# A change to a kernel

A Trainium2 kernel in Tile for eight cores. Each change is traced through the code before it is run; then its result is given, and at the end why.

## The inputs

From the reference program:

~~~python
D_MODEL = 1024
BATCH = 1
SEQ = 1024
DEPTH = 1
HEAD_DIM = 64
NSA_HEADS = 4
NSA_KV_HEADS = 1
NSA_GROUP = NSA_HEADS // NSA_KV_HEADS
CMP_BLOCK = 32
CMP_STRIDE = 16
SEL_BLOCK = 32
SEL_TOPK = 4
WINDOW = 512
FORCE_SCORE = 1.0e4
S5_WIDTH = 256
S5_GROUP = 16
S5_GROUPS = S5_WIDTH // S5_GROUP
S5_STATE = 64
SB_HEADS = 4
D_FF = 2048
CONV_WIDTH = 3
Q_BLOCK = 128
NORM_EPS = 1e-6
NEG_INF = -1e30
N_BRANCHES = 3
NSA_Q = NSA_HEADS * HEAD_DIM
NSA_KV = NSA_KV_HEADS * HEAD_DIM
SB_WIDTH = SB_HEADS * HEAD_DIM
OFF_NSA_Q = 0
OFF_CMP = OFF_NSA_Q + NSA_Q
OFF_SEL = OFF_CMP + 2 * NSA_KV
OFF_WIN = OFF_SEL + 2 * NSA_KV
OFF_NSA_G = OFF_WIN + 2 * NSA_KV
OFF_S5 = OFF_NSA_G + NSA_HEADS * 3
OFF_SB = OFF_S5 + S5_WIDTH
OFF_MG = OFF_SB + 3 * SB_WIDTH
IN_COLS = OFF_MG + N_BRANCHES * D_MODEL
kernel_name = 'hybrid_nsa_s5_stickbreak_convffn'
~~~

The reference program's inputs, by name, type and shape, before any split over the cores:

~~~text
x: bfloat16 [1, 1024, 1024]
norm_mix: bfloat16 [1, 1024]
w_in: bfloat16 [1, 1024, 4748]
nsa_q_gain: bfloat16 [1, 64]
nsa_k_gain: bfloat16 [1, 3, 64]
cmp_pe: bfloat16 [1, 32, 64]
cmp_wk: bfloat16 [1, 1, 32, 64, 64]
cmp_wv: bfloat16 [1, 1, 32, 64, 64]
s5_a_re: bfloat16 [1, 16, 64]
s5_a_im: bfloat16 [1, 16, 64]
s5_log_dt: bfloat16 [1, 16]
s5_b_re: bfloat16 [1, 16, 64, 16]
s5_b_im: bfloat16 [1, 16, 64, 16]
s5_c_re: bfloat16 [1, 16, 16, 64]
s5_c_im: bfloat16 [1, 16, 16, 64]
s5_d: bfloat16 [1, 16, 16]
s5_w_glu: bfloat16 [1, 256, 256]
w_br_nsa: bfloat16 [1, 256, 1024]
w_br_s5: bfloat16 [1, 256, 1024]
w_br_sb: bfloat16 [1, 256, 1024]
w_out: bfloat16 [1, 1024, 1024]
norm_ffn: bfloat16 [1, 1024]
w_up: bfloat16 [1, 1024, 4096]
conv_w: bfloat16 [1, 3, 4096]
conv_b: bfloat16 [1, 4096]
w_down: bfloat16 [1, 2048, 1024]
~~~

## The kernel

This version passes the check below. Parts that the changes do not touch are left out, as marked.

~~~python
import math
import numpy as np
import ml_dtypes
import concourse.bass as bass
import concourse.tile as tile
from concourse import mybir
from concourse.kernels.custom_comms.mesh import tile_mesh_allgather_device, tile_mesh_alltoall_device
F32 = mybir.dt.float32
BF = mybir.dt.bfloat16
AF = mybir.ActivationFunctionType
OP = mybir.AluOpType
AX = mybir.AxisListType
NEG = -1e30
GROUPS = [list(range(8))]
MAGIC = 12582912.0
EPS = 1e-6
SLOPES = [2.0 ** (-2.0 * (i + 1)) for i in range(4)]
PAY = 102
def input_shard_spec():
    g = (None, ("core_a", "core_b", "hbm"), None)
    g4 = (None, ("core_a", "core_b", "hbm"), None, None)
    return {
        "s5_a_re": g, "s5_a_im": g, "s5_log_dt": (None, ("core_a", "core_b", "hbm")),
        "s5_b_re": g4, "s5_b_im": g4, "s5_c_re": g4, "s5_c_im": g4, "s5_d": g,
    }
def _tables():
# ... lines 27 to 68 left out
    qw[2] = qw[3] = np.repeat(SLOPES, 128)
    ident = np.eye(128, dtype=np.float32)
    key = np.arange(128)
    mown_s = np.where((key[None, :] <= q[:, None]) & (key[None, :] // 32 == q[:, None] // 32), 0.0, NEG)
# ... lines 73 to 79 left out
        for p_ in range(128):
            rpl[p_, r, 32 * r + p_ % 32] = 1.0
    shift = np.zeros((128, 130), np.float32)
    shift[np.arange(128), np.arange(128) + 2] = 2.0
    cb = np.concatenate([ident, mown_s, mown_w, mw0, ones, bones, tri, -ones,
                         rpl.reshape(128, 512), shift], axis=1)
    cf = np.zeros((128, 128 + 2 + 262 + 5), np.float32)
    cf[:, 0:128] = ident
    cf[:64, 128] = 1.0
    cf[64:, 129] = 1.0
# ... lines 90 to 93 left out
def kernel(tc, ins, outs):
    nc = tc.nc
    V, S, G, T = nc.vector, nc.scalar, nc.gpsimd, nc.tensor
# ... lines 97 to 105 left out
    d_cf = nc.inline_tensor(cfc, name="cfc")
    from contextlib import ExitStack
    with ExitStack() as es:
        cp = es.enter_context(tc.tile_pool(name="const", bufs=1))
        wst = es.enter_context(tc.tile_pool(name="wst", bufs=5))
        pp = es.enter_context(tc.tile_pool(name="psum", bufs=7, space=bass.MemoryType.PSUM))
        pacc = es.enter_context(tc.tile_pool(name="pacc", bufs=1, space=bass.MemoryType.PSUM))
        def chunk(shape, name):
            return wst.tile(shape, BF, name=name, tag="w")
        def ps(shape, dt=F32, name="ps"):
            return pp.tile(shape, dt, name=name, tag="ps")
        cur = {}
        KEEP = {"cb", "ptf", "gT", "cwT", "hTw", "epst", "onef", "xo", "xh", "Gt", "send", "recv", "oaT"}
        def c1(shape, dt=F32, name=None, tag=None):
            return (cp if name in KEEP else cur["c"]).tile(shape, dt, name=name, **({"tag": tag} if tag else {}))
        def w1(shape, dt=F32, name=None, bufs=None):
            return cur["w"].tile(shape, dt, name=name, tag=name, **({"bufs": bufs} if bufs else {}))
        done = set()
        def need(*names):
            while not all(n in done for n in names):
                yield
        def weave(*gens):
            gens = list(gens)
            while gens:
                for g in list(gens):
                    try:
                        next(g)
                    except StopIteration:
                        gens.remove(g)
        pending, loaded = [], []
        def after(later, earlier, sync=False):
            tc.add_manual_dep(later.ins, earlier.ins.name, mybir.DependencyInfo(
                mybir.DependencyClass.Sync if sync else mybir.DependencyClass.NoSync, mybir.DependencyReason.DATA), reason="order")
        def act(out, in_, func, **kw):
            i = S.activation(out, in_, func, **kw)
            after(i, loaded[-1])
            pending.append(i)
        def table(set_name):
            ld = S.preload_act_table_set(set_name)
            for i in pending + loaded[-1:]:
                after(ld, i)
            pending.clear()
            loaded.append(ld)
        mix = ExitStack()
        cur["c"] = mix.enter_context(tc.tile_pool(name="mix", bufs=1))
        cur["w"] = mix.enter_context(tc.tile_pool(name="mixw", bufs=2))
# ... lines 152 to 154 left out
        cf = c1([128, cfc.shape[1]], F32, "cf")
        nrm = c1([16, 128], BF, "nrm")
        xn = chunk([128, 8, 1024], "xn")
        wraw = chunk([128, 8, 896], "wraw")
        wKC = c1([128, 8, 128], BF, "wKC", tag="t1")
        wK = c1([128, 8, 128], BF, "wK", tag="t2")
        wVU = c1([128, 8, 96], BF, "wVU")
        s5p = c1([128, 3], BF, "s5p")
        s5b = c1([128, 2, 16], BF, "s5b")
# ... lines 164 to 170 left out
        table("natural_log_exp_and_others")
        S.dma_start(out=nrm[0:8, :], in_=ins["norm_mix"][0].rearrange("(k p) -> k p", p=128))
        S.dma_start(out=nrm[8:16, :], in_=ins["norm_ffn"][0].rearrange("(k p) -> k p", p=128))
        S.dma_start(out=s5p[:, 0:1], in_=ins["s5_a_re"][0].rearrange("g p -> (g p)").unsqueeze(1))
        S.dma_start(out=s5p[:, 1:2], in_=ins["s5_a_im"][0].rearrange("g p -> (g p)").unsqueeze(1))
        for g in range(2):
            S.dma_start(out=s5p[64 * g:64 * g + 64, 2:3], in_=ins["s5_log_dt"][0:1, g:g + 1].to_broadcast([64, 1]))
        nc.sync.dma_start(out=cb[:, 0:128], in_=d_cb[:, 0:128])
        for tb in range(8):
            nc.sync.dma_start(out=xn[:, tb, :], in_=x[0, 128 * tb:128 * tb + 128, :])
            if tb == 1:
                nc.sync.dma_start(out=cf[:], in_=d_cf[:, :])
            if tb == 4:
                nc.sync.dma_start(out=wraw[:, :, 256:320], in_=wr[:, :, 256:320])
        nc.sync.dma_start(out=wraw[:, :, 0:256], in_=wr[:, :, 0:256])
        nc.sync.dma_start(out=wraw[:, :, 320:652], in_=wr[:, :, 320:652])
        nc.sync.dma_start(out=cb[:, 128:], in_=d_cb[:, 128:])
        ident = cb[:, 0:128]
        ident4 = ident.unsqueeze(1).to_broadcast([128, 4, 128])
        mown_s, mown_w, mw0 = cb[:, 128:256], cb[:, 256:384], cb[:, 384:512]
        ones, bones, tri, nones = cb[:, 512:640], cb[:, 640:768], cb[:, 768:896], cb[:, 896:1024]
        rpl = cb[:, 1024:1536].rearrange("p (r c) -> p r c", r=4)
        shift = cb[:, 1536:1666]
        identf = cf[:, 0:128]
        nc.sync.dma_start(out=wraw[:, :, 768:832], in_=wr[:, :, bass.ds(908 + hd, 64)])
        nc.sync.dma_start(out=wraw[:, :, 832:896], in_=wr[:, :, bass.ds(1164 + hd, 64)])
        nc.sync.dma_start(out=wraw[:, :, 704:768], in_=wr[:, :, bass.ds(1420 + hd, 64)])
        nc.sync.dma_start(out=wVU[:, :, 64:96], in_=wr[:, :, bass.ds(652 + 32 * pid, 32)])
        G.dma_start(out=s5b[:, 0, :], in_=ins["s5_b_re"][0].rearrange("g p c -> (g p) c"))
        G.dma_start(out=s5b[:, 1, :], in_=ins["s5_b_im"][0].rearrange("g p c -> (g p) c"))
        G.dma_start(out=s5cn[:, 0, :], in_=ins["s5_c_re"][0].rearrange("g c p -> (g c) p"))
        G.dma_start(out=s5cn[:, 1, :], in_=ins["s5_c_im"][0].rearrange("g c p -> (g c) p"))
        for t_ in range(4):
            G.dma_start(out=s5d[32 * t_:32 * t_ + 32, :], in_=ins["s5_d"][0].rearrange("g c -> (g c)").unsqueeze(1))
        G.dma_start(out=g3[:, 0, :], in_=ins["nsa_q_gain"][0:1, :].to_broadcast([128, 64]))
        G.dma_start(out=g3[:, 1:4, :].rearrange("p j d -> p (j d)"),
                    in_=ins["nsa_k_gain"][0].rearrange("j d -> (j d)").unsqueeze(0).to_broadcast([128, 192]))
# ... lines 208 to 238 left out
        VV = c1([128, 12, 2, 65], BF, "VV")
# ... lines 240 to 256 left out
        wglu = wbrg[:, 6:8].rearrange("p a (b e) -> p (a b) e", e=256)
        for t_ in range(4):
            nc.sync.dma_start(out=wglu[32 * t_:32 * t_ + 32], in_=ins["s5_w_glu"][0].rearrange("(r c) e -> c r e", c=32))
        for b, nme in enumerate(("w_br_nsa", "w_br_s5", "w_br_sb")):
            nc.sync.dma_start(out=wbr[:, b], in_=ins[nme][0].rearrange("(k p) c -> p k c", p=128))
        wup = []
        wupr = ins["w_up"][0].rearrange("(k p) (v c) -> p k v c", p=128, v=2)
        def rsq(out, in_, scale, p=128):
            act(out, in_, AF.Ln, bias=epst[0:p, :], scale=scale)
            act(out, out, AF.Exp, scale=-0.5)
        gT = c1([128, 16], F32, "gT")
        cwT = c1([128, 128], F32, "cwT")
        peT = c1([64, 32], BF, "peT")
        gq = c1([128, 3, 64], F32, "gq")
        peT3 = c1([128, 16], BF, "peT3")
        hT = c1([128, 8, 1024], BF, "hT", tag="hT")
        ss = c1([128, 8], F32, "ss")
        rs = c1([128, 8], F32, "rs")
        R = c1([128, 1024], F32, "R")
        U = c1([128, 256], BF, "U")
        shared = {}
        gb = gT[:, 0:8].unsqueeze(2)
        def transposes(hf):
            for k2 in range(4):
                p_ = ps([128, 2, 512], BF)
                for b in range(4):
                    for kk in range(2):
                        T.transpose(p_[:, kk, 128 * b:128 * b + 128], xn[:, 4 * hf + b, 128 * (2 * k2 + kk):128 * (2 * k2 + kk) + 128], ident)
                dst = hT[:, 2 * k2:2 * k2 + 2, 512 * hf:512 * hf + 512]
                if k2 % 2 == 0:
                    S.copy(dst, p_[:])
                else:
                    V.tensor_copy(dst, p_[:])
        def stats(tb, on_act):
            if on_act:
                jk = w1([128, 1024], BF, "sbe")
                S.activation(jk[:], xn[:, tb], AF.Square, accum_out=ss[:, tb:tb + 1])
            else:
                jk = w1([128, 1024], BF, "kct")
                V.scalar_tensor_tensor(jk[:], xn[:, tb], 1.0, xn[:, tb], OP.mult, OP.mult, accum_out=ss[:, tb:tb + 1])
        for tb in range(2):
            stats(tb, tb % 2 == 0)
        sf = c1([128, 3], F32, "sf")
        V.tensor_copy(sf[:], s5p[:])
        are, aim = sf[:, 0:1], sf[:, 1:2]
        act(sf[:, 2:3], sf[:, 2:3], AF.Exp)
        zz = c1([128, 2], F32, "zz")
        V.tensor_scalar(zz[:], sf[:, 0:2], sf[:, 2:3], None, OP.mult)
        turn = c1([128, 1], F32, "turn")
        tr = c1([128, 1], F32, "tr")
        V.tensor_scalar(turn[:], zz[:, 1:2], 1.0 / (2 * math.pi), None, OP.mult)
        V.tensor_scalar(tr[:], turn[:], MAGIC, MAGIC, OP.add, OP.subtract)
        V.tensor_tensor(turn[:], turn[:], tr[:], OP.subtract)
        ph = c1([128, 2, 262], F32, "ph")
        V.tensor_scalar(ph[:, 0], cf[:, 130:392], turn[:], None, OP.mult)
        V.tensor_scalar(ph[:, 1], ph[:, 0], 0.25, None, OP.add)
        for i in range(2):
            rr = w1([128, 262], F32, "f512", bufs=1)
            V.tensor_scalar(rr[:], ph[:, i], MAGIC, MAGIC, OP.add, OP.subtract)
            V.tensor_tensor(ph[:, i], ph[:, i], rr[:], OP.subtract)
        E = c1([128, 5], F32, "E")
        act(E[:], cf[:, 392:397], AF.Exp, scale=zz[:, 0:1])
        table("trig_and_small")
        act(ph[:], ph[:], AF.Sin, scale=6.283184)
        sinT, cosT = ph[:, 0], ph[:, 1]
        table("natural_log_exp_and_others")
        for tb in range(2, 4):
            stats(tb, tb % 2 == 0)
        transposes(0)
        p_ = ps([128, 16], BF)
        T.transpose(p_[:], nrm[:], ident[0:16, 0:16])
        V.tensor_copy(gT[:], p_[:])
        for k in range(8):
            gk = gT[:, k:k + 1]
            V.tensor_scalar(wKC[:, k, 0:64], wraw[:, k, 256:320], gk, None, OP.mult)
            V.scalar_tensor_tensor(wKC[:, k, 64:128], wraw[:, k, 256:320], gk, wKC[:, k, 0:64], OP.mult, OP.subtract)
        for tb in range(4, 8):
            stats(tb, tb != 5)
        transposes(1)
        G.tensor_tensor(wK[:].rearrange("p k (a d) -> p k a d", a=2),
                        wraw[:, :, 384:640].rearrange("p k (a b d) -> p k a b d", a=2, b=2)[:, :, :, 0],
                        gb.unsqueeze(3).to_broadcast([128, 8, 2, 64]), OP.mult)
        PR = c1([128, 5], F32, "PR")
        PI = c1([128, 5], F32, "PI")
        qv = c1([128, 6], F32, "qv")
        Bb = c1([128, 2, 16], F32, "Bb")
        Cc = c1([128, 2, 16], F32, "Cc")
        D = c1([128, 2, 5, 16], F32, "D")
        W = c1([128, 2, 4, 16], F32, "W")
        t5 = c1([128, 4, 5, 16], F32, "t5")
        CA = c1([128, 2, 8, 2, 16], BF, "CA")
        BP = c1([128, 2, 7, 2, 16], BF, "BP")
        WX = c1([128, 2, 4, 2, 16], BF, "WX")
# ... lines 350 to 352 left out
        cdup = c1([32, 2, 2, 64], BF, "cdup")
        def s5_small():
            G.tensor_copy(cdup[:], s5cn[:].unsqueeze(2).to_broadcast([32, 2, 2, 64]))
            G.tensor_tensor(PR[:], E[:], cosT[:, 257:262], OP.mult)
            G.tensor_tensor(PI[:], E[:], sinT[:, 257:262], OP.mult)
            yield
            V.tensor_scalar(qv[:, 0:1], PR[:, 1:2], -1.0, None, OP.add)
            V.tensor_tensor(qv[:, 1:2], are, are, OP.mult)
            V.scalar_tensor_tensor(qv[:, 1:2], aim, aim, qv[:, 1:2], OP.mult, OP.add)
            V.reciprocal(qv[:, 1:2], qv[:, 1:2])
            yield
            V.tensor_tensor(qv[:, 2:3], qv[:, 0:1], are, OP.mult)
            V.scalar_tensor_tensor(qv[:, 2:3], PI[:, 1:2], aim, qv[:, 2:3], OP.mult, OP.add)
            V.tensor_tensor(qv[:, 3:4], qv[:, 0:1], aim, OP.mult)
            V.scalar_tensor_tensor(qv[:, 3:4], PI[:, 1:2], are, qv[:, 3:4], OP.mult, OP.subtract)
            V.tensor_scalar(qv[:, 4:6], qv[:, 2:4], qv[:, 1:2], None, OP.mult)
            yield
            bt = c1([128, 2, 16], F32, "bt")
            V.tensor_scalar(bt[:], s5b[:], qv[:, 5:6], None, OP.mult)
            V.scalar_tensor_tensor(Bb[:, 0], s5b[:, 0], qv[:, 4:5], bt[:, 1], OP.mult, OP.subtract)
            V.scalar_tensor_tensor(Bb[:, 1], s5b[:, 1], qv[:, 4:5], bt[:, 0], OP.mult, OP.add)
            yield
            p_ = ps([128, 2, 32], BF)
            for i in range(2):
                T.transpose(p_[:, i], cdup[:, i].rearrange("p a d -> p (a d)"), ident[0:32, 0:32])
            for g in range(2):
                V.tensor_copy(Cc[64 * g:64 * g + 64], p_[64 * g:64 * g + 64, :, 16 * g:16 * g + 16])
            yield
            def products(vr, vi, n):
                sh = [128, n, 16]
                a = lambda v: v[:, 0:n].unsqueeze(2).to_broadcast(sh)
                b = lambda v: v.unsqueeze(1).to_broadcast(sh)
                for j, (u_, v_) in enumerate(((PR, vr), (PI, vi), (PR, vi), (PI, vr))):
                    G.tensor_tensor(t5[:, j, 0:n], a(u_), b(v_), OP.mult)
            products(Bb[:, 0], Bb[:, 1], 4)
            G.tensor_tensor(W[:, 0], t5[:, 0, 0:4], t5[:, 1, 0:4], OP.subtract)
            G.tensor_tensor(W[:, 1], t5[:, 2, 0:4], t5[:, 3, 0:4], OP.add)
            yield
            sh4 = [128, 2, 2, 16]
            gmb = gm.unsqueeze(1).unsqueeze(3).to_broadcast(sh4)
            for t_ in range(4):
                G.tensor_tensor(WX[:, :, t_], W[:, :, 3 - t_].unsqueeze(2).to_broadcast(sh4), gmb, OP.mult)
            G.tensor_tensor(BP[:, :, 3], Bb[:].unsqueeze(2).to_broadcast(sh4), gmb, OP.mult)
            yield
            products(Cc[:, 0], Cc[:, 1], 5)
            G.tensor_tensor(D[:, 0], t5[:, 0], t5[:, 1], OP.subtract)
            V.scalar_tensor_tensor(D[:, 1], t5[:, 2], -1.0, t5[:, 3], OP.mult, OP.subtract)
            sh5 = [128, 5, 2, 16]
            for i in range(2):
                G.tensor_tensor(CA[:, i, 3:8], D[:, i].unsqueeze(2).to_broadcast(sh5),
                                gm.unsqueeze(1).unsqueeze(3).to_broadcast(sh5), OP.mult)
            done.add("s5s")
        def s5_setup():
            yield from need("K", "s5s")
            W1 = c1([128, 2, 128], BF, "W1")
            p_ = ps([128, 2, 128], BF)
            for i in range(2):
                T.transpose(p_[:, i], WX[:, i].rearrange("p t g c -> p (t g c)"), ident)
            V.tensor_copy(W1[:], p_[:])
            yield
            CAf = CA[:].rearrange("p i t g c -> p i (t g c)")
            BPf = BP[:].rearrange("p i t g c -> p i (t g c)")
            p_ = ps([128, 128])
            for t_ in range(4):
                for i in range(2):
                    o = 32 * (3 - t_)
                    T.matmul(p_[:], BPf[:, i, o:o + 128], CAf[:, i, o:o + 128], start=t_ == 0 and i == 0, stop=t_ == 3 and i == 1)
            dv = c1([128, 1], F32, "dv")
            G.tensor_copy(dv[:], s5d[:])
            TP = c1([128, 128], BF, "TP")
            V.scalar_tensor_tensor(TP[:], identf, dv[:], p_[:], OP.mult, OP.add)
            shared.update(W1=W1, CAf=CAf, TP=TP)
            done.add("s5p")
        hTw = c1([128, 8, 130], BF, "hTw")
        ppe = c1([64, 2, 64], F32, "ppe")
        hlo = c1([128, 8, 128], BF, "hlo", tag="t4")
        KC2 = c1([128, 1024], BF, "KC2")
        VCU = c1([128, 1024], BF, "VCU")
        Vsb = c1([128, 8, 2, 64], BF, "Vsb")
        QT = c1([64, 512], BF, "QT")
        KT = c1([64, 1024], BF, "KT")
        gts = c1([128, 4, 3], F32, "gts")
        def pe_terms():
            p_ = ps([64, 32], BF)
            T.transpose(p_[:], pe2[:], ident[0:32, 0:32])
            V.tensor_copy(peT[:], p_[:])
            p_ = ps([128, 16], BF)
            T.transpose(p_[:], pe3[:], ident[0:16, 0:16])
            V.tensor_copy(peT3[:], p_[:])
            p_ = ps([64, 2, 64])
            for l in range(32):
                T.matmul(p_[0:63, 0], peT[:, l:l + 1].to_broadcast([64, 63]), wk2[0:64, l], start=l == 0, stop=l == 31)
            for a in range(16):
                T.matmul(p_[0:63, 1], peT3[:, a:a + 1].to_broadcast([128, 63]), wv2[:, a], start=a == 0, stop=a == 15)
            V.tensor_copy(ppe[0:63], p_[0:63])
            yield
        def window():
            yield from need("R")
            xTw = c1([128, 8, 130], BF, "xTw", tag="t3")
            Rw = c1([128, 130], F32, "Rw")
            V.tensor_copy(xTw[:, :, 2:130], hT[:, :, bass.ds(128 * pid, 128)])
            V.tensor_copy(xTw[:, :, 0:2], hT[:, :, bass.ds(xrow, 2)])
            V.tensor_copy(Rw[:, 2:130], R[:, bass.ds(128 * pid, 128)])
            V.tensor_copy(Rw[:, 0:2], R[:, bass.ds(xrow, 2)])
            yield
            for k in range(8):
                hf_ = w1([128, 130], F32, "hf_")
                V.scalar_tensor_tensor(hf_[:], xTw[:, k], gT[:, k:k + 1], Rw[:], OP.mult, OP.mult)
                S.copy(hTw[:, k], hf_[:])
                G.tensor_tensor(hlo[:, k], hf_[:, 2:130], hTw[:, k, 2:130], OP.subtract)
                yield
            done.add("win")
            G.tensor_tensor(wraw[:, :, 768:896], wraw[:, :, 768:896], gb.to_broadcast([128, 8, 128]), OP.mult)
            G.tensor_tensor(wVU[:, :, 64:96], wVU[:, :, 64:96], gb.to_broadcast([128, 8, 32]), OP.mult)
            G.tensor_tensor(wVU[:, :, 0:64], wraw[:, :, 320:384], gb.to_broadcast([128, 8, 64]), OP.mult)
            yield
            for a in (448, 576, 704):
                G.tensor_tensor(wraw[:, :, a:a + 64], wraw[:, :, a:a + 64], gb.to_broadcast([128, 8, 64]), OP.mult)
            done.add("fold")
        def proj():
            pkc = []
            for n in range(2):
                c_ = slice(512 * n, 512 * n + 512)
                p_ = ps([128, 512])
                for k in range(8):
                    T.matmul(p_[:], wKC[:, k], hT[:, k, c_], start=k == 0, stop=k == 7)
                pkc.append(p_)
            rsq(rs[:], ss[:], 1.0 / 1024)
            for n in range(2):
                c_ = slice(512 * n, 512 * n + 512)
                p_ = ps([128, 512])
                for b in range(4):
                    T.matmul(p_[:, 128 * b:128 * b + 128], rs[:, 4 * n + b:4 * n + b + 1].to_broadcast([128, 128]), identf, start=True, stop=True)
                if n:
                    V.tensor_copy(R[:, c_], p_[:])
                else:
                    S.copy(R[:, c_], p_[:])
            done.add("R")
            yield
            for n in range(2):
                c_ = slice(512 * n, 512 * n + 512)
                p_ = pkc[n]
                t_ = w1([128, 512], F32, "kct")
                V.tensor_tensor(t_[:], p_[:], R[:, c_], OP.mult)
                S.copy(KC2[0:64, c_], t_[0:64])
                d_ = w1([128, 512], F32, "kd", bufs=1)
                V.tensor_tensor(d_[64:128, :], t_[0:64], KC2[0:64, c_], OP.subtract)
                V.tensor_tensor(KC2[64:128, c_], d_[64:128, :], t_[64:128], OP.add)
                yield
            done.add("kc")
            yield from pe_terms()
            for n in range(2):
                c_ = slice(512 * n, 512 * n + 512)
                p_ = ps([128, 512])
                for k in range(8):
                    T.matmul(p_[:], wK[:, k], hT[:, k, c_], start=k == 0, stop=k == 7)
                kt_ = w1([128, 512], F32, "kct")
                V.tensor_tensor(kt_[:], p_[:], R[:, c_], OP.mult)
                sq = w1([128, 512], BF, "sq", bufs=1)
                S.activation(sq[:], kt_[:], AF.Square)
# ... lines 513 to 515 left out
                rk = w1([128, 512], F32, "kd", bufs=1)
                rsq(rk[:], p2[:], 1.0 / 64)
                yield
                V.tensor_tensor(Ksel[0:64, c_], kt_[0:64, :], rk[0:64, :], OP.mult)
                G.tensor_tensor(Kwin[64:128, 512 + 512 * n:1024 + 512 * n], kt_[64:128, :], rk[64:128, :], OP.mult)
                yield
            V.tensor_copy(KWl[64:128, :], Kwin[64:128, bass.ds(128 * pid, 640)])
            V.tensor_copy(Kown[0:64, :], Ksel[0:64, bass.ds(128 * pid, 128)])
            V.tensor_copy(Kown[96:128, :], Ksel[96:128, bass.ds(128 * pid, 128)])
            done.add("K")
            yield
            yield from need("win")
            pq = ps([128, 268])
            for k in range(8):
                T.matmul(pq[:, 0:256], hTw[:, k, 2:130], wraw[:, k, 0:256], start=k == 0, stop=False)
            for k in range(8):
                T.matmul(pq[:, 0:256], hlo[:, k], wraw[:, k, 0:256], start=False, stop=k == 7)
            for k in range(8):
                T.matmul(pq[:, 256:268], hTw[:, k, 2:130], wraw[:, k, 640:652], start=k == 0, stop=k == 7)
            shared["pq"] = pq
            done.add("q")
            yield
            yield from need("fold")
            QTf = c1([64, 512, 2], BF, "QTf", tag="t4")
            for n in range(2):
                c_ = slice(512 * n, 512 * n + 512)
                p_ = ps([128, 512])
                for k in range(8):
                    T.matmul(p_[:], wraw[:, k, 768:896], hT[:, k, c_], start=k == 0, stop=k == 7)
                V.scalar_tensor_tensor(QTf[:, 256 * n:256 * n + 256].rearrange("p a b -> p (a b)"), p_[0:64, :], 0.125, R[0:64, c_], OP.mult, OP.mult)
                V.tensor_tensor(KT[:, c_], p_[64:128, :], R[64:128, c_], OP.mult)
                yield
            G.tensor_copy(QT[:].unsqueeze(2), QTf[:, :, bass.ds(pid % 2, 1)])
            done.add("sb")
            yield
            for n in range(2):
                c_ = slice(512 * n, 512 * n + 512)
                p_ = ps([128, 512])
                for k in range(8):
                    T.matmul(p_[0:96, :], wVU[:, k], hT[:, k, c_], start=k == 0, stop=k == 7)
                V.tensor_tensor(VCU[0:64, c_], p_[0:64, :], R[0:64, c_], OP.mult)
                for t_ in range(4):
                    V.tensor_tensor(U[32 * t_:32 * t_ + 32, 128 * n:128 * n + 128],
                                    p_[64:96, :].rearrange("p (j t) -> p t j", t=4)[:, t_],
                                    R[64:96, c_].rearrange("p (j t) -> p t j", t=4)[:, t_], OP.mult)
                yield
            G.tensor_copy(VCU[64:128, 0:1023], VCU[0:64, 1:1024])
            done.add("U")
            for t2 in range(4):
                p_ = ps([128, 2, 192])
                for a in range(2):
                    tb = 2 * t2 + a
                    hb = hT[:, :, 128 * tb:128 * tb + 128]
                    for k in range(8):
                        T.matmul(p_[:, a], hb[:, k],
                                 wraw[:, k, 384:768].rearrange("p (v e d) -> p v e d", v=3, e=2)[:, :, 1], start=k == 0, stop=k == 7)
                for a in range(2):
                    tb = 2 * t2 + a
                    S.activation(VV[:, 4 + tb, :, 0:64], p_[:, a, 0:128].rearrange("p (b d) -> p b d", b=2), AF.Copy, scale=rs[:, tb:tb + 1])
                    V.tensor_scalar(Vsb[:, tb], p_[:, a, 128:192].unsqueeze(1).to_broadcast([128, 2, 64]), rs[:, tb:tb + 1], None, OP.mult)
                yield
            G.tensor_copy(VVl[:], VV[:, bass.ds(pid, 5)])
            shared["pta"] = c1([128, 16, 512], BF, "pta", tag="hT")
            done.add("V")
        oaT = c1([128, 2, 130], BF, "oaT")
        oacc = c1([128, 4, 64], F32, "oacc")
        send = c1([128, 8, PAY], BF, "send")
        recv = c1([128, 8, PAY], BF, "recv")
        G.memset(send[:], 0.0)
        def branch(Q, rowp, natural, own, ownmask, ttiles, vsrc, gi, nm):
            mx = c1([128, 4, 3], F32, "mx" + nm)
            ns = len(natural)
            for h in range(4):
                for i, (rhs, m) in enumerate(natural):
                    p_ = ps([128, 512])
                    if m is not None:
                        T.matmul(p_[:, 0:128], ident, m, start=True, stop=False, skip_group_check=True)
                    T.matmul(p_[:], Q[:, 128 * h:128 * h + 128], rhs, start=m is None, stop=True, skip_group_check=True)
                    V.tensor_reduce(mx[:, h, i:i + 1], p_[:], AX.X, OP.max)
                    yield
            p_ = ps([128, 4, 128])
            for h in range(4):
                T.matmul(p_[:, h], Q[:, 128 * h:128 * h + 128], own, start=True, stop=False)
                T.matmul(p_[:, h], ident, ownmask, start=False, stop=True)
            V.tensor_reduce(mx[:, :, ns:ns + 1].rearrange("p h o -> p (h o)"), p_[:], AX.X, OP.max)
            yield
            m4 = c1([128, 4], F32, "m4" + nm)
            V.tensor_reduce(m4[:], mx[:, :, 0:ns + 1], AX.X, OP.max, negate=True)
            dg = w1([128, 4, 128], BF, "dg", bufs=1)
            V.tensor_tensor(dg[:], ident.unsqueeze(1).to_broadcast([128, 4, 128]), m4[:].unsqueeze(2).to_broadcast([128, 4, 128]), OP.mult)
            yield
            p_ = ps([1, 512])
            T.matmul(p_[:], ones[:, 0:1], dg[:].rearrange("p h q -> p (h q)"), start=True, stop=True)
            V.tensor_copy(Q[rowp:rowp + 1, :], p_[:])
            yield
            yield from need("V")
            pts = []
            pta = shared["pta"][:, 0:5] if nm == "w" else shared["pta"][:, 5:14]
            for i, (lhs, m) in enumerate(ttiles):
                p_ = ps([128, 512])
                T.matmul(p_[:], lhs, Q[:], start=True, stop=m is None)
                if m is not None:
                    T.matmul(p_[:], m, ident4, start=False, stop=True)
                pt = pta[:, i]
# ... lines 620 to 633 left out
        def nsa_q():
            yield from need("q")
            pq = shared["pq"]
            qsq = w1([128, 256], F32, "t256", bufs=1)
            S.activation(qsq[:], pq[:, 0:256], AF.Square)
            qss = c1([128, 4], F32, "qss")
            V.tensor_reduce(qss[:], qsq[:].rearrange("p (h d) -> p h d", h=4), AX.X, OP.add)
            rsq(qss[:], qss[:], 1.0 / 64)
            yield
            qn = c1([128, 4, 64], F32, "qn")
            V.tensor_tensor(qn[:], pq[:, 0:256].rearrange("p (h d) -> p h d", h=4), qss[:].unsqueeze(2).to_broadcast([128, 4, 64]), OP.mult)
            V.tensor_scalar(gts[:].rearrange("p a b -> p (a b)"), pq[:, 256:268], -1.0, 80.0, OP.mult, OP.min)
            act(gts[:], gts[:], AF.Exp)
            q3 = c1([128, 4, 2, 64], BF, "q3", tag="t6")
            qc = c1([128, 4, 64], F32, "qc", tag="t5")
            bc4 = lambda j: gq[:, j:j + 1].to_broadcast([128, 4, 64])
            V.tensor_tensor(qc[:], qn[:], bc4(0), OP.mult)
            G.tensor_tensor(q3[:, :, 1], qn[:], bc4(2), OP.mult)
            G.tensor_tensor(q3[:, :, 0], qn[:], bc4(1), OP.mult)
            yield
            QC = c1([64, 512], F32, "QC")
            p_ = ps([64, 512])
            for h in range(4):
                T.transpose(p_[:, 128 * h:128 * h + 128], qc[:, h], identf)
            S.copy(QC[:], p_[:])
            shared["QC"] = QC
            G.tensor_scalar(gts[:], gts[:], 1.0, None, OP.add)
            V.reciprocal(gts[:], gts[:])
            yield
            p_ = ps([128, 512], BF)
            for h in range(4):
                T.transpose(p_[:, 128 * h:128 * h + 128], q3[:, h].rearrange("p a d -> p (a d)"), ident)
            V.tensor_copy(Qwin[64:128, :], p_[64:128, :])
            V.tensor_copy(Qsel[0:64, :], p_[0:64, :])
            done.add("Q")
        def nsa_c():
            yield from need("kc")
            kcr = KC2[:].rearrange("p (n b) -> p b n", b=16)
            vcr = VCU[:].rearrange("p (n b) -> p b n", b=16)
            pk = ps([64, 64])
            for l in range(32):
                T.matmul(pk[0:63, :], kcr[:, l % 16, l // 16:l // 16 + 63], wk2[:, l], start=l == 0, stop=l == 31)
            kcs = c1([64, 64], F32, "kcs")
            V.tensor_tensor(kcs[0:63, :], pk[0:63, :], ppe[0:63, 0], OP.add)
            kss = c1([64, 1], F32, "kss")
            jk2 = w1([64, 64], F32, "jk2", bufs=1)
            S.activation(jk2[0:63, :], kcs[0:63, :], AF.Square, accum_out=kss[0:63, :])
            rsq(kss[0:63, :], kss[0:63, :], 1.0 / 64, p=63)
            kcn = c1([64, 64], F32, "kcn")
            G.memset(kcn[:], 0.0)
# ... lines 684 to 687 left out
            KC = c1([64, 64], F32, "KC")
            V.tensor_copy(KC[:], p_[:])
            yield from need("Q")
            QC = shared["QC"]
            pcs = ps([128, 4, 64])
# ... lines 693 to 697 left out
            V.tensor_reduce(cm[:], cs[:], AX.X, OP.max)
            V.tensor_tensor(cs[:], cs[:], cm[:].unsqueeze(2).to_broadcast([128, 4, 64]), OP.subtract)
            act(cs[:], cs[:], AF.Exp)
            yield
# ... lines 702 to 709 left out
            P = c1([128, 66], F32, "P")
# ... lines 711 to 729 left out
            p_ = ps([32, 128], BF)
            T.transpose(p_[:], smk[:], ident)
            V.tensor_copy(Qsel[64:96, :].rearrange("p (h q) -> p h q", h=4), p_[:].unsqueeze(1).to_broadcast([32, 4, 128]))
            done.add("sel")
            yield
            yield from need("U")
# ... lines 736 to 752 left out
            done.add("oacc")
        def nsa_w():
            yield from need("K", "Q")
            for _ in branch(Qwin, 0, [(KWl[:, 0:512], mw0)], KWl[:, 512:640], mown_w,
                            [(KWl[:, 128 * i:128 * i + 128], mw0 if i == 0 else (mown_w if i == 4 else None)) for i in range(5)],
                            [VVl[:, i, 1] for i in range(5)], 2, "w"):
                yield
            done.add("w")
        def nsa_s():
            yield from need("K", "Q", "sel")
            for _ in branch(Qsel, 96, [(Ksel[:, 0:512], None), (Ksel[:, 512:1024], None)], Kown[:], mown_s,
                            [(Ksel[:, 128 * i:128 * i + 128], None) for i in range(8)] + [(Kown[:], mown_s)],
                            [VV[:, 4 + i, 0] for i in range(8)] + [VVl[:, 4, 0]], 1, "s"):
                yield
            yield from need("w", "oacc")
            oab = c1([128, 256], BF, "oab")
            V.tensor_copy(oab[:].rearrange("p (h d) -> p h d", h=4), oacc[:])
            p_ = ps([128, 2, 128], BF)
            for i in range(2):
                T.transpose(p_[:, i], oab[:, 128 * i:128 * i + 128], ident)
            V.tensor_copy(oaT[:, :, 2:130], p_[:])
            V.tensor_copy(send[:, :, 98:102].rearrange("p s (a b) -> p s a b", a=2),
                          oaT[:, :, 128:130].unsqueeze(1).to_broadcast([128, 8, 2, 2]))
        def sb():
            yield from need("sb")
            sps = {}
            A = c1([128, 512], BF, "sbA")
            G.memset(A[:], 0.0)
            pos = pacc.tile([128, 512], F32, name="pos", tag="acc")
            def first(kt):
                c0 = 128 * (kt // 2)
                N = 512 - c0
                p_ = ps([128, 512])
                T.matmul(p_[:, 0:N], KT[:, 128 * kt:128 * kt + 128], QT[:, c0:512], start=True, stop=True)
                e = w1([128, 512], F32, "sbe")
                V.tensor_scalar(e[:, 0:N], p_[:, 0:N], 40.0, None, OP.min)
                act(e[:, 0:N], e[:, 0:N], AF.Exp)
                act(e[:, 0:N], e[:, 0:N], AF.Ln, bias=onef[:])
                yield
                sp = c1([128, N], BF, f"sp{kt}")
                V.tensor_tensor(sp[:, 0:N], p_[:, 0:N], e[:, 0:N], OP.max)
                G.tensor_tensor(sp[:, 0:128], sp[:, 0:128], ptb[:, 128 * (kt % 2):128 * (kt % 2) + 128], OP.mult)
                sps[kt] = sp
            def second(kt):
                c0 = 128 * (kt // 2)
                N = 512 - c0
                p_ = ps([128, 512])
                T.matmul(p_[:, 0:N], KT[:, 128 * kt:128 * kt + 128], QT[:, c0:512], start=True, stop=False)
                if kt < 7:
                    T.matmul(p_[:, 0:N], nones, A[:, c0:512], start=False, stop=False)
                T.matmul(p_[:, 0:N], tri, sps[kt][:, 0:N], start=False, stop=True)
                if kt > 0:
                    G.tensor_tensor(A[:, c0:512], A[:, c0:512], sps[kt][:, 0:N], OP.add)
                w = w1([128, 512], BF, "sw")
                act(w[:, 0:N], p_[:, 0:N], AF.Exp)
                yield
                V.scalar_tensor_tensor(w[:, 0:128], w[:, 0:128], 1.0, ptb[:, 128 * (kt % 2):128 * (kt % 2) + 128], OP.min, OP.mult)
                if N > 128:
                    V.tensor_scalar(w[:, 128:N], w[:, 128:N], 1.0, None, OP.min)
                T.matmul(pos[:, c0:512], Vsb[:, kt].rearrange("p a d -> p (a d)"), w[:, 0:N], start=kt == 7, stop=kt == 0, skip_group_check=True)
            yield from first(7)
            yield from first(6)
            yield from need("V")
            for kt in range(7, -1, -1):
                if kt > 1:
                    yield from first(kt - 2)
                    yield
                yield from second(kt)
                yield
            posr = pos[:].rearrange("p (s i) -> p s i", s=8)
            S.copy(send[:, :, 34:98], posr)
            S.copy(send[:, 1:8, 33:34], posr[:, 0:7, 63:64])
        def s5_main():
            yield from need("U", "s5p")
            W1, CAf, TP = (shared[k] for k in ("W1", "CAf", "TP"))
            pv = ps([128, 2, 256])
            for i in range(2):
                T.matmul(pv[:, i], W1[:, i], U[:], start=True, stop=True)
            ta = c1([128, 2, 256], F32, "s5ta", tag="t1")
            tb_ = c1([128, 2, 256], F32, "s5tb", tag="t2")
            cj, sj = cosT[:, 1:257], sinT[:, 1:257]
            V.tensor_tensor(ta[:], pv[:], cj.unsqueeze(1).to_broadcast([128, 2, 256]), OP.mult)
            V.tensor_tensor(tb_[:], pv[:], sj.unsqueeze(1).to_broadcast([128, 2, 256]), OP.mult)
            yield
            G.tensor_tensor(ta[:, 0], ta[:, 0], tb_[:, 1], OP.add)
            G.tensor_tensor(ta[:, 1], ta[:, 1], tb_[:, 0], OP.subtract)
            yield
            ww = c1([128, 2, 257], F32, "ww", tag="t3")
            V.memset(ww[:, :, 0:1], 0.0)
            for i in range(2):
                V.tensor_tensor_scan(ww[:, i, 1:257], E[:, 4:5].to_broadcast([128, 256]), ta[:, i], 0.0, OP.mult, OP.add)
                yield
            cj, sj = cosT[:, 0:256], sinT[:, 0:256]
            G.tensor_tensor(ta[:], ww[:, :, 0:256], cj.unsqueeze(1).to_broadcast([128, 2, 256]), OP.mult)
            V.tensor_tensor(tb_[:], ww[:, :, 0:256], sj.unsqueeze(1).to_broadcast([128, 2, 256]), OP.mult)
            yield
            SS = c1([128, 2, 256], BF, "SS")
            G.tensor_tensor(SS[:, 0], ta[:, 0], tb_[:, 1], OP.subtract)
            G.tensor_tensor(SS[:, 1], ta[:, 1], tb_[:, 0], OP.add)
            yield
            yield
            py = ps([128, 256])
            T.matmul(py[:], TP[:], U[:], start=True, stop=False)
            for i in range(2):
                T.matmul(py[:], CAf[:, i, 128:256], SS[:, i], start=False, stop=i == 1)
            ysb = c1([128, 256], F32, "ysb")
            V.tensor_copy(ysb[:], py[:])
            shared["ysb"] = ysb
        Gt = c1([128, 8, 3, 130], BF, "Gt")
        def gates():
            yield from need("q")
            for b in range(3):
                for d0 in (0, 3, 6):
                    nd = min(3, 8 - d0)
                    p_ = ps([128, 3, 130])
                    for d in range(nd):
                        dt = d0 + d
                        for k in range(8):
                            T.matmul(p_[:, d], wmg[b][:, k, 128 * dt:128 * dt + 128], hTw[:, k], start=k == 0, stop=k == 7)
                    S.copy(Gt[:, d0:d0 + nd, b], p_[:, 0:nd])
                    yield
        def misc():
            p_ = ps([128, 128], BF)
            T.transpose(p_[:], cwn[:], ident)
            V.tensor_copy(cwT[:], p_[:])
            yield
        for j in range(3):
            G.tensor_tensor(gq[:, j], g3[:, 0], g3[:, 1 + j], OP.mult)
        G.tensor_scalar(gq[:], gq[:], 0.125, None, OP.mult)
        weave(proj(), window(), nsa_q(), nsa_c(), nsa_s(), nsa_w(), sb(), s5_small(), s5_setup(), s5_main(), gates())
        weave(misc())
        wout = chunk([128, 8, 1024], "wout")
        nc.sync.dma_start(out=wout[:], in_=ins["w_out"][0].rearrange("(k p) c -> p k c", p=128))
        for j in range(3):
            t = chunk([128, 8, 2, 512], f"wup{j}")
            for v in range(2):
                nc.sync.dma_start(out=t[:, :, v, :], in_=wupr[:, :, v, 512 * j:512 * j + 512])
            wup.append(t)
        table("gelu_apprx_tanh_and_others")
        act(send[:, :, 1:33], shared["ysb"][:].rearrange("p (s j) -> p s j", s=8), AF.Gelu_apprx_tanh)
        V.tensor_copy(send[:, 1:8, 0:1], send[:, 0:7, 32:33])
        tile_mesh_alltoall_device(tc, recv[:], send[:], replica_groups=GROUPS)
        for b in range(3):
            act(Gt[:, :, b], Gt[:, :, b], AF.Tanh, scale=0.5)
        mix.close()
        cur["c"] = es.enter_context(tc.tile_pool(name="post", bufs=1, reuse_waits="tile"))
        cur["w"] = es.enter_context(tc.tile_pool(name="postw", bufs=2, reuse_waits="tile"))
        late = []
        t = c1([128, 8, 2, 512], BF, "wup3")
        for v in range(2):
            late.append(nc.sync.dma_start(out=t[:, :, v, :], in_=wupr[:, :, v, 1536:2048]))
        wup.append(t)
# ... lines 905 to 917 left out
        for e_ in range(2):
            sl = slice(64 * e_, 64 * e_ + 64)
            for a in range(2):
                V.tensor_copy(ocT[sl, a], rv[sl, a, e_])
        YD = c1([128, 8, 4, 33], BF, "YD")
        G.memset(YD[:], 0.0)
        for t_ in range(4):
            sl = slice(32 * t_, 32 * t_ + 32)
            G.tensor_copy(YD[sl, :, t_, :], recv[sl, :, 0:33])
        YDf = YD[:].rearrange("p r t j -> p r (t j)")
        obT = c1([128, 2, 132], BF, "obT")
# ... lines 929 to 941 left out
        MT = c1([128, 8, 130], BF, "MT")
# ... lines 943 to 955 left out
        for dt in range(8):
            cs_ = slice(128 * dt, 128 * dt + 128)
            p_ = ps([128, 130])
            T.matmul(p_[:, 0:2], xh[:, cs_], shift[0:2, 2:4], start=True, stop=False, skip_group_check=True)
# ... lines 960 to 1001 left out
~~~

## The check

Each version is built for the chip and then run in the instruction-level simulator with its race detector on. The run must end, and the outputs must be finite and agree with the reference within bounds. A version can fail by a data race, a semaphore race, a deadlock, NaN or inf, wrong values, a read of memory that it has not written, or a refusal by the build. The simulator fills memory that was never written with NaN and refuses most reads of bytes that still belong to an earlier tile. Tile gives a tile its slot at its first write; tiles of one tag take their slots in the order in which the code first writes them, while other ready work may be reordered; a deadlock over slots is found when the kernel is built. The race detector takes semaphore waits and drains, with what follows from them, as order. Queue order serves between TensorE's matmuls and transposes, except in the row-tile case below; on another engine it does not order a compute instruction's write after an earlier compute instruction's read, whatever the distance. It also counts as data races, when nothing orders them, two engines on one PSUM bank and 32-partition quadrant, reads included; two matmuls from different row tiles of one tiling mode into one bank and quadrant; and two Pool instructions in which different Q7 cores both read or both write the same 16 partitions, the cores being counted from each operand's start partition. A wait on an engine's compute instruction covers its earlier compute instructions. Most reads of SBUF or PSUM bytes last written under another tensor's name are refused, padding included.

## Change 1, to the kernel above

~~~diff
--- before.py
+++ after.py
@@ -125,13 +125,13 @@
             while not all(n in done for n in names):
                 yield
         def weave(*gens):
-            gens = list(gens)
+            gens = [g if isinstance(g, tuple) else (g, 1) for g in gens]
             while gens:
-                for g in list(gens):
-                    try:
-                        next(g)
-                    except StopIteration:
-                        gens.remove(g)
+                for e in list(gens):
+                    for _ in range(e[1]):
+                        if next(e[0], gens) is gens:
+                            gens.remove(e)
+                            break
         pending, loaded = [], []
         def after(later, earlier, sync=False):
             tc.add_manual_dep(later.ins, earlier.ins.name, mybir.DependencyInfo(
@@ -294,8 +294,21 @@
             else:
                 jk = w1([128, 1024], BF, "kct")
                 V.scalar_tensor_tensor(jk[:], xn[:, tb], 1.0, xn[:, tb], OP.mult, OP.mult, accum_out=ss[:, tb:tb + 1])
-        for tb in range(2):
+        for tb in range(4):
             stats(tb, tb % 2 == 0)
+        transposes(0)
+        rsq(rs[:, 0:4], ss[:, 0:4], 1.0 / 1024)
+        p_ = ps([128, 16], BF)
+        T.transpose(p_[:], nrm[:], ident[0:16, 0:16])
+        V.tensor_copy(gT[:], p_[:])
+        for k in range(8):
+            gk = gT[:, k:k + 1]
+            V.tensor_scalar(wKC[:, k, 0:64], wraw[:, k, 256:320], gk, None, OP.mult)
+            V.scalar_tensor_tensor(wKC[:, k, 64:128], wraw[:, k, 256:320], gk, wKC[:, k, 0:64], OP.mult, OP.subtract)
+        for tb in range(4, 8):
+            stats(tb, tb != 5)
+        transposes(1)
+        rsq(rs[:, 4:8], ss[:, 4:8], 1.0 / 1024)
         sf = c1([128, 3], F32, "sf")
         V.tensor_copy(sf[:], s5p[:])
         are, aim = sf[:, 0:1], sf[:, 1:2]
@@ -320,19 +333,6 @@
         act(ph[:], ph[:], AF.Sin, scale=6.283184)
         sinT, cosT = ph[:, 0], ph[:, 1]
         table("natural_log_exp_and_others")
-        for tb in range(2, 4):
-            stats(tb, tb % 2 == 0)
-        transposes(0)
-        p_ = ps([128, 16], BF)
-        T.transpose(p_[:], nrm[:], ident[0:16, 0:16])
-        V.tensor_copy(gT[:], p_[:])
-        for k in range(8):
-            gk = gT[:, k:k + 1]
-            V.tensor_scalar(wKC[:, k, 0:64], wraw[:, k, 256:320], gk, None, OP.mult)
-            V.scalar_tensor_tensor(wKC[:, k, 64:128], wraw[:, k, 256:320], gk, wKC[:, k, 0:64], OP.mult, OP.subtract)
-        for tb in range(4, 8):
-            stats(tb, tb != 5)
-        transposes(1)
         G.tensor_tensor(wK[:].rearrange("p k (a d) -> p k a d", a=2),
                         wraw[:, :, 384:640].rearrange("p k (a b d) -> p k a b d", a=2, b=2)[:, :, :, 0],
                         gb.unsqueeze(3).to_broadcast([128, 8, 2, 64]), OP.mult)
@@ -445,6 +445,7 @@
             for a in range(16):
                 T.matmul(p_[0:63, 1], peT3[:, a:a + 1].to_broadcast([128, 63]), wv2[:, a], start=a == 0, stop=a == 15)
             V.tensor_copy(ppe[0:63], p_[0:63])
+            done.add("pe")
             yield
         def window():
             yield from need("R")
@@ -459,7 +460,7 @@
                 hf_ = w1([128, 130], F32, "hf_")
                 V.scalar_tensor_tensor(hf_[:], xTw[:, k], gT[:, k:k + 1], Rw[:], OP.mult, OP.mult)
                 S.copy(hTw[:, k], hf_[:])
-                G.tensor_tensor(hlo[:, k], hf_[:, 2:130], hTw[:, k, 2:130], OP.subtract)
+                V.tensor_tensor(hlo[:, k], hf_[:, 2:130], hTw[:, k, 2:130], OP.subtract)
                 yield
             done.add("win")
             G.tensor_tensor(wraw[:, :, 768:896], wraw[:, :, 768:896], gb.to_broadcast([128, 8, 128]), OP.mult)
@@ -477,16 +478,10 @@
                 for k in range(8):
                     T.matmul(p_[:], wKC[:, k], hT[:, k, c_], start=k == 0, stop=k == 7)
                 pkc.append(p_)
-            rsq(rs[:], ss[:], 1.0 / 1024)
-            for n in range(2):
-                c_ = slice(512 * n, 512 * n + 512)
                 p_ = ps([128, 512])
                 for b in range(4):
                     T.matmul(p_[:, 128 * b:128 * b + 128], rs[:, 4 * n + b:4 * n + b + 1].to_broadcast([128, 128]), identf, start=True, stop=True)
-                if n:
-                    V.tensor_copy(R[:, c_], p_[:])
-                else:
-                    S.copy(R[:, c_], p_[:])
+                S.copy(R[:, c_], p_[:])
             done.add("R")
             yield
             for n in range(2):
@@ -500,7 +495,6 @@
                 V.tensor_tensor(KC2[64:128, c_], d_[64:128, :], t_[64:128], OP.add)
                 yield
             done.add("kc")
-            yield from pe_terms()
             for n in range(2):
                 c_ = slice(512 * n, 512 * n + 512)
                 p_ = ps([128, 512])
@@ -523,7 +517,7 @@
             V.tensor_copy(Kown[0:64, :], Ksel[0:64, bass.ds(128 * pid, 128)])
             V.tensor_copy(Kown[96:128, :], Ksel[96:128, bass.ds(128 * pid, 128)])
             done.add("K")
-            yield
+            yield from pe_terms()
             yield from need("win")
             pq = ps([128, 268])
             for k in range(8):
@@ -548,19 +542,6 @@
             G.tensor_copy(QT[:].unsqueeze(2), QTf[:, :, bass.ds(pid % 2, 1)])
             done.add("sb")
             yield
-            for n in range(2):
-                c_ = slice(512 * n, 512 * n + 512)
-                p_ = ps([128, 512])
-                for k in range(8):
-                    T.matmul(p_[0:96, :], wVU[:, k], hT[:, k, c_], start=k == 0, stop=k == 7)
-                V.tensor_tensor(VCU[0:64, c_], p_[0:64, :], R[0:64, c_], OP.mult)
-                for t_ in range(4):
-                    V.tensor_tensor(U[32 * t_:32 * t_ + 32, 128 * n:128 * n + 128],
-                                    p_[64:96, :].rearrange("p (j t) -> p t j", t=4)[:, t_],
-                                    R[64:96, c_].rearrange("p (j t) -> p t j", t=4)[:, t_], OP.mult)
-                yield
-            G.tensor_copy(VCU[64:128, 0:1023], VCU[0:64, 1:1024])
-            done.add("U")
             for t2 in range(4):
                 p_ = ps([128, 2, 192])
                 for a in range(2):
@@ -577,6 +558,20 @@
             G.tensor_copy(VVl[:], VV[:, bass.ds(pid, 5)])
             shared["pta"] = c1([128, 16, 512], BF, "pta", tag="hT")
             done.add("V")
+            yield
+            for n in range(2):
+                c_ = slice(512 * n, 512 * n + 512)
+                p_ = ps([128, 512])
+                for k in range(8):
+                    T.matmul(p_[0:96, :], wVU[:, k], hT[:, k, c_], start=k == 0, stop=k == 7)
+                V.tensor_tensor(VCU[0:64, c_], p_[0:64, :], R[0:64, c_], OP.mult)
+                for t_ in range(4):
+                    V.tensor_tensor(U[32 * t_:32 * t_ + 32, 128 * n:128 * n + 128],
+                                    p_[64:96, :].rearrange("p (j t) -> p t j", t=4)[:, t_],
+                                    R[64:96, c_].rearrange("p (j t) -> p t j", t=4)[:, t_], OP.mult)
+                yield
+            G.tensor_copy(VCU[64:128, 0:1023], VCU[0:64, 1:1024])
+            done.add("U")
         oaT = c1([128, 2, 130], BF, "oaT")
         oacc = c1([128, 4, 64], F32, "oacc")
         send = c1([128, 8, PAY], BF, "send")
@@ -667,7 +662,7 @@
             V.tensor_copy(Qsel[0:64, :], p_[0:64, :])
             done.add("Q")
         def nsa_c():
-            yield from need("kc")
+            yield from need("kc", "pe")
             kcr = KC2[:].rearrange("p (n b) -> p b n", b=16)
             vcr = VCU[:].rearrange("p (n b) -> p b n", b=16)
             pk = ps([64, 64])
@@ -859,9 +854,9 @@
             V.tensor_copy(ysb[:], py[:])
             shared["ysb"] = ysb
         Gt = c1([128, 8, 3, 130], BF, "Gt")
-        def gates():
+        def gates(bs):
             yield from need("q")
-            for b in range(3):
+            for b in bs:
                 for d0 in (0, 3, 6):
                     nd = min(3, 8 - d0)
                     p_ = ps([128, 3, 130])
@@ -879,7 +874,7 @@
         for j in range(3):
             G.tensor_tensor(gq[:, j], g3[:, 0], g3[:, 1 + j], OP.mult)
         G.tensor_scalar(gq[:], gq[:], 0.125, None, OP.mult)
-        weave(proj(), window(), nsa_q(), nsa_c(), nsa_s(), nsa_w(), sb(), s5_small(), s5_setup(), s5_main(), gates())
+        weave(proj(), window(), nsa_q(), nsa_c(), nsa_s(), nsa_w(), (sb(), 3), s5_small(), s5_setup(), s5_main(), gates((0, 1)))
         weave(misc())
         wout = chunk([128, 8, 1024], "wout")
         nc.sync.dma_start(out=wout[:], in_=ins["w_out"][0].rearrange("(k p) c -> p k c", p=128))
@@ -892,6 +887,7 @@
         act(send[:, :, 1:33], shared["ysb"][:].rearrange("p (s j) -> p s j", s=8), AF.Gelu_apprx_tanh)
         V.tensor_copy(send[:, 1:8, 0:1], send[:, 0:7, 32:33])
         tile_mesh_alltoall_device(tc, recv[:], send[:], replica_groups=GROUPS)
+        weave(gates((2,)))
         for b in range(3):
             act(Gt[:, :, b], Gt[:, :, b], AF.Tanh, scale=0.5)
         mix.close()
~~~

### Trace

1. Hunks in order.
 - `weave`: entries become (generator, count); `next(e[0], gens) is gens` marks exhaustion.
 - Prologue: stats 0..7, `transposes`, `gT` and `wKC` move ahead of the S5 phases. `rs` is computed in two halves there.
 - `pe_terms` adds "pe".
 - `hlo` subtraction goes from Pool to Vector.
 - `proj`: `pkc` and R tiles interleave; both R copies go to Scalar; the `rsq` there is gone.
 - `pe_terms` moves after "K"; `nsa_c` needs "pe".
 - The V block, with `pta` (tag "hT"), moves before the U block.
 - `gates(bs)`: b = 0, 1 in the weave, b = 2 after the all-to-all. `sb` gets 3 steps per round.

2. `weave`. Does the sentinel misfire? Generators yield None, and `None is gens` is false. On exhaustion the default `gens` is returned, the entry is removed and the inner loop breaks; iteration is over `list(gens)`. `(sb(), 3)` is a tuple; `gates((2,))` is a generator and gets count 1. A `need` polled three times yields three times. The loop is sound.

3. Prologue. `rsq(rs[:, 0:4], ss[:, 0:4], ...)` reads columns 0..3, written by the accumulators of stats 0..3; the second half reads 4..7 after stats 4..7. `rsq` is defined above these lines. Its Ln and Exp go through `act`, ordered after `loaded[-1]`, the first `natural_log_exp_and_others`. `table("trig_and_small")` adds edges from everything in `pending`, these included. The Trainium skill states that this set holds both exp and ln, and that a function missing from the active set gives wrong results silently, which a pass that puts a load before every activation that needs one normally prevents; the edges are present. `epst` is set in an omitted place.

4. `gT` and `wKC`. Their inputs `nrm`, `ident`, `wraw[:, :, 256:320]` come from DMAs traced earlier. `gT` is written before the `gk` reads and before the later `wK` and `window` uses. Vector merely waits earlier for `wraw`; none of that depends on the S5 phases.

5. `hlo`. `V.tensor_tensor(hlo[:, k], hf_[:, 2:130], hTw[:, k, 2:130], OP.subtract)` has two SBUF inputs, both starting at partition 0, and a bf16 SBUF output. `hTw[:, k]` is written by `S.copy` just before. Legal, and Tile adds the wait across engines.

6. `proj`. ps tiles in order are pkc0, R0, pkc1, R1. R tiles release at their `S.copy`; two `pkc` tiles remain until the kct multiply, which reads R. That holds at most two long-lived slots of seven. The four R matmuls fill disjoint 128-column pieces, each a completed group. Every `rs` column read (4n+b, 0..7) is written in step 3.

7. `pe_terms`. Who writes `ppe` before `nsa_c` reads `ppe[0:63, 0]`? `done.add("pe")` follows the copy into `ppe`, and `nsa_c` has `need("kc", "pe")`. `proj` comes first in each round, so the writes are traced first. It waits for nothing from `nsa_c`, so no trace-time loop arises.

8. V before U. `pta` takes the tag of `hT`, whose pool has bufs=1, yet the U matmuls still read `hT[:, k, c_]` after `pta` is declared. Does `pta` overwrite live data? The slot passes at the first write, and `hT`'s release depends on all its accessors, the U matmuls among them. The overwrite therefore waits; the question becomes a deadlock over slots.

9. Rounds for step 8. Round r: `proj` adds "V" and yields. Branches standing at `need("V")` then write a score tile `p_ = ps(...)` whose evacuation into `pta[:, i]` waits for `hT`. Round r+1: `proj` emits U n=0. Round r+2: U n=1. Round r+3: "U" is added.
 Held score tiles occupy ps slots, and ps tiles are first written in code order. The loop tail of `branch` is left out. If it yields once per tile, `nsa_s` and `nsa_w` hold at most 2 tiles before U n=0 and at most 4 before U n=1; with seven slots, at least three remain. U's own tiles are evacuated by Vector ops reading R, not `pta`. With U n=1 done, `hT` releases, `pta` gets its slot, and the held tiles drain.
 Without such a yield, `nsa_s` writes its nine tiles in one turn, and this bound does not hold. The printed part of `branch` yields after each natural-score tile, but that does not establish the omitted line.

10. Do `sb`'s tiles join the held ones? `first` and `second` read `p_` into `e`, `sp` and `w`; none uses `pta`. `sbe` and `sw` have two buffers, and `first` finishes with its `e` before the next `first` starts. Three steps per round do not change the order inside the one generator. `Vsb` is written before "V". No extra holder.

11. `oacc`. "oacc" is now reached after "U", hence after "V", whereas U formerly preceded V. The initial write and the branch additions are in omitted lines. The printed final read is guarded by `need("w", "oacc")`. Whether a branch addition may be traced before the initial write cannot be settled from the printed lines.

12. U consumers. `s5_main` needs "U" and "s5p"; `nsa_c` reads `VCU` after `need("U")`. The Pool copy into `VCU[64:128, 0:1023]` follows its Vector writer, a traced dependency. `wVU` is folded before "fold", which `proj` awaited earlier.

13. `gates((2,))`. `wmg[2]` is read after the `wout` and `wup` DMAs are traced. A `wup` chunk that takes its slot among the five must wait for those matmuls. Those matmuls need `hTw` (a KEEP tile), `wmg[2]` and ps slots, none of which depends on `wup` or the all-to-all. No cycle. `Gt[:, :, 2]` is filled for d0 = 0, 3, 6 (3+3+2 = 8) before the Tanh over b = 2. The `S.copy` is safe under the gelu set, since copy is in every set. It precedes `mix.close()`.

14. Weighing. No printed line gives a race, an illegal operand or an unwritten read. The riskiest access is the U matmuls' read of `hT` after `pta` is requested on the same slot; release on all accessors closes the overwrite, and at most four of seven ps slots held keeps it from deadlock if `branch` yields per tile. The remaining dangers are a slot deadlock there, then the order of `oacc`. The forecast is a pass, with deadlock as the chief alternative.

Verdict before the run: it passes the check (chance of passing: 60 in 100).

### Result

The version passed the check.

## Why change 1 passed

A near version read memory that it had not written, or went out of bounds:

~~~text
concourse.bass_interp.WorkerFailure: Worker process crashed during simulation: 1 (exit code 1), 2 (exit code 1), 3 (exit code 1), 4 (exit code 1), 5 (exit code 1), 6 (exit code 1), 7 (exit code 1), 8 (exit code 1)
Worker 1 raised RuntimeError: Attempt to read data for sbuf tensor ppe_410 (id: 81) accessed memory that's uninitialized
(The other workers' errors are in this exception's `raised`, and on stderr.)
~~~

From that version to this one (the hunks that bear on the fault; 6 others are left out):

~~~diff
--- before.py
+++ after.py
@@ -446,4 +446,5 @@
                 T.matmul(p_[0:63, 1], peT3[:, a:a + 1].to_broadcast([128, 63]), wv2[:, a], start=a == 0, stop=a == 15)
             V.tensor_copy(ppe[0:63], p_[0:63])
+            done.add("pe")
             yield
         def window():
@@ -661,5 +663,5 @@
             done.add("Q")
         def nsa_c():
-            yield from need("kc")
+            yield from need("kc", "pe")
             kcr = KC2[:].rearrange("p (n b) -> p b n", b=16)
             vcr = VCU[:].rearrange("p (n b) -> p b n", b=16)
~~~

The weakest place is `ppe`. In the passing kernel `done.add("kc")` was followed at once by `yield from pe_terms()`, whose first yield comes after `V.tensor_copy(ppe[0:63], p_[0:63])`. So "kc" and the write of `ppe` fell in one turn of `proj`, and `need("kc")` was enough for `nsa_c`.

The change puts `pe_terms` after `done.add("K")`, four printed yields of `proj` later (lines 513 to 515, inside that loop, are left out). With `need("kc")` alone, `nsa_c` would take its turn in the round that adds "kc" and issue `V.tensor_tensor(kcs[0:63, :], pk[0:63, :], ppe[0:63, 0], OP.add)` before any write of `ppe` is traced. Tile tracks dependencies from the accesses it has traced, so such a read gets no wait on a later write.

The near version has neither `done.add("pe")` nor "pe" in `need`. Its message names `ppe_410` as uninitialized. The message does not name the reading instruction; the `kcs` add is the only read of `ppe` in the printed lines. The new flag follows the copy into `ppe`, and `yield from need("kc", "pe")` holds the read behind it. The rule comes from the message and from the check, which fails a read of memory that the version has not written; the order comes from the code.

On a chip. No chip run of this version is shown, and a pass in the simulator leaves that open.

The trace in hindsight. The forecast was right. Step 7 decided it: it named the flag, the write and the read that the near version gets wrong, though it did not say what protected them before. Step 1 is false in "stats 0..7 ... move ahead": `stats` 0 and 1 already stood there, and only 2 to 7 moved. Step 14 ranked the `hT` slot first and left `ppe` out.

Steps 9 and 11 rested on left-out lines. The pass settles for this build that the held score tiles cause no slot deadlock and that the order around `oacc` gives no fault the check can see. The assumed yield per tile remains unproved.

To carry over. When a block inside a woven generator moves so that a yield comes between a `done` flag and the block, check every consumer that waits on that flag for buffers the block writes. A flag that is set after the moved write, or one with no yield between it and the write, keeps such a consumer behind it.
